# A change to a kernel

A Trainium2 kernel in raw Bass. Each change is traced through the code before it is run; then its result is given, and at the end why.

## The inputs

From the reference program:

~~~python
D_MODEL = 1024
BATCH = 1
SEQ = 256
DEPTH = 2
MEM_LEN = 256
EPS = 1e-6
RW_HEAD = 64
RW_HEADS = D_MODEL // RW_HEAD
RW_DECAY_LORA = 64
RW_AAA_LORA = 64
RW_MV_LORA = 32
RW_GN_EPS = 64e-5
GDN_HEAD = 128
GDN_HEADS = D_MODEL // GDN_HEAD
GDN_CONV = 4
GDN_CHUNK = 64
MLA_HEADS = 8
MLA_HEAD = D_MODEL // MLA_HEADS
MLA_Q_RANK = 256
MLA_KV_RANK = 256
IDX_HEADS = 8
IDX_HEAD = 64
TOPK_MAX = 256
Q_BLOCK = 128
XA_HEADS = 4
XA_HEAD = D_MODEL // XA_HEADS
D_FF = 2816
N_EXPERTS = 8
TOP_K = 2
D_FF_EXPERT = 3584
N_DENSE = (DEPTH + 1) // 2
N_MOE = DEPTH // 2
A_SPLITS = (D_MODEL, D_MODEL, D_MODEL, RW_DECAY_LORA, RW_AAA_LORA)
B_SPLITS = (3 * D_MODEL, GDN_HEADS, GDN_HEADS)
C_SPLITS = (MLA_Q_RANK, MLA_KV_RANK, IDX_HEAD, IDX_HEADS)
A_IN = sum(A_SPLITS)
B_IN = sum(B_SPLITS)
C_IN = sum(C_SPLITS)
G_IN = 3 * D_MODEL
D_IN = A_IN + B_IN + C_IN + G_IN
kernel_name = 'hybrid_rwkv7_gdn_dsa_moe_block'
~~~

The reference program's inputs, by name, type and shape:

~~~text
x: float32 [1, 256, 1024]
mem: float32 [1, 256, 1024]
norm_mix: float32 [2, 1024]
w_in: float32 [2, 1024, 9944]
rw_mu: float32 [2, 3200]
rw_w0: float32 [2, 1024]
rw_w2: float32 [2, 64, 1024]
rw_a0: float32 [2, 1024]
rw_a2: float32 [2, 64, 1024]
rw_k_k: float32 [2, 1024]
rw_k_a: float32 [2, 1024]
rw_r_k: float32 [2, 16, 64]
rw_gn_g: float32 [2, 1024]
rw_gn_b: float32 [2, 1024]
rw_v0: float32 [1, 1024]
rw_v1: float32 [1, 1024, 32]
rw_v2: float32 [1, 32, 1024]
gdn_conv: float32 [2, 4, 3072]
gdn_A_log: float32 [2, 8]
gdn_dt_bias: float32 [2, 8]
gdn_norm_g: float32 [2, 128]
mla_q_norm: float32 [2, 256]
mla_w_uq: float32 [2, 256, 1024]
mla_kv_norm: float32 [2, 256]
mla_w_uk: float32 [2, 256, 8, 128]
mla_w_uv: float32 [2, 256, 8, 128]
idx_w_q: float32 [2, 256, 512]
idx_k_g: float32 [2, 64]
idx_k_b: float32 [2, 64]
w_mix_out: float32 [2, 1024, 1024]
mem_norm: float32 [1024]
norm_xattn: float32 [2, 1024]
xa_w_q: float32 [2, 1024, 1024]
xa_w_kv: float32 [2, 1024, 2048]
xa_w_o: float32 [2, 1024, 1024]
norm_ffn: float32 [2, 1024]
ffn_w_gate: float32 [1, 1024, 2816]
ffn_w_up: float32 [1, 1024, 2816]
ffn_w_down: float32 [1, 2816, 1024]
moe_router: float32 [1, 1024, 8]
moe_w_gate: float32 [1, 8, 1024, 3584]
moe_w_up: float32 [1, 8, 1024, 3584]
moe_w_down: float32 [1, 8, 3584, 1024]
final_norm: float32 [1024]
~~~

## The kernel

This version passes the check below. Parts that the changes do not touch are left out, as marked.

~~~python
import itertools
import math
from contextlib import ExitStack
import numpy as np
import concourse.bass as bass
from concourse import mybir
F32 = mybir.dt.float32
F32R = mybir.dt.float32r
ALU = mybir.AluOpType
ACT = mybir.ActivationFunctionType
AX = mybir.AxisListType
P = 128
D = 1024
T = 256
LAYERS = 2
KT = D // P
# ... lines 17 to 26 left out
NE = 8
# ... lines 28 to 31 left out
SLOT = 2048
# ... lines 33 to 77 left out
SEMS = ("in_dma par_dma mem_dma wl_dma slot0 slot1 slot2 slot3 slot4 slot5 weights_used "
        "dve_step act_step norm_ss norm_ms norm_sd rout_dma norm_xn norm_x0 norm_r norm_T feat_ready feat_half x_new "
        "x_hi x_lo mix_hi mix_lo proj_full proj_evac raw_free gate_sig rkv_ready vlow_full vlow vres_full vres_sig vres_done "
# ... lines 81 to 90 left out
class Counter:
# ... lines 92 to 95 left out
    def inc(self, name):
        self.sent[name] = self.sent.get(name, 0) + 1
        self.latest = name
        return self.sems[name], 1
    def last(self):
        return self.sems[self.latest], self._at(self.latest, self.sent[self.latest])
    def need(self, name, k=1, spare=0, view=None):
        n = self.seen[name, view] = self.seen.get((name, view), 0) + k
        return self._at(name, n - spare) if n > spare else None
    def skip(self, name, k, view=None):
        self.seen[name, view] = self.seen.get((name, view), 0) + k
# ... lines 107 to 115 left out
def build(nc, x, mem, consts, params, w_in, w2, a2, v1, v2, w_uq, w_uk, w_uv, w_qI, w_mix, xa_q, xa_kv, xa_o,
          ff_g, ff_u, ff_d, router, me_g, me_u, me_d, final_norm, v_first, out):
    ctx = ExitStack()
    with ctx:
        def sb(name, shape):
            return ctx.enter_context(nc.sbuf_tensor(name, shape, F32))
        S = {n: ctx.enter_context(nc.semaphore(n)) for n in SEMS}
# ... lines 123 to 128 left out
        RINGF = MIX_SLOTS * SLOT + 27 * TAPS
# ... lines 130 to 132 left out
        gates = sb("gates", [P, TT, NE])
# ... lines 134 to 136 left out
        yacc = sb("yacc", [P, KT, T])
        MIXF = 28608
        NORM_AT = 16384
        arena = sb("arena", [P, MIXF])
        arena_end = nc.sbuf_base
# ... lines 142 to 148 stand in the diff
        mix_lo = [nc.alloc_sbuf_tensor_at(f"mix_lo{i}", [P, SLOT], F32R, offset=ring_end - 4 * (RINGF - i * SLOT)) for i in range(MIX_SLOTS)]
        def view(buf, start, *shape):
            v = buf[:, start:start + math.prod(shape)]
            names = "abcd"[:len(shape)]
            if len(shape) > 1:
                v = v.rearrange(f"p ({' '.join(names)}) -> p {' '.join(names)}", **dict(zip(names, shape)))
            return v
        def area(*shape):
            nonlocal at
            v = view(arena, at, *shape)
            at += math.prod(shape)
            assert at <= MIXF
            return v
        yflat = yacc[:, :, :].rearrange("p a b -> p (a b)")
        xn = view(arena, NORM_AT, TT, D)
        sqj = view(arena, NORM_AT + TT * D, D)
# ... lines 165 to 170 stand in the diff
        gate_rw = tmp[:, 8:16, :]
        lora, vlo = area(T), area(T)
        vf_at = at
        ZR, BKt, Vad, GA, GB, XT = (area(4, 4, P) for _ in range(6))
        vfirst = view(arena, vf_at, KT, T)
# ... lines 176 to 182 left out
        X1, BK, VV = view(yflat, 0, 4, P), view(yflat, 512, 8, P), view(yflat, 1536, 4, P)
# ... lines 184 to 187 left out
        gbt = view(arena, 22 * T, TT, 16)
# ... lines 189 to 198 left out
        gVU, gW = area(2, 4, P), view(arena, ab_at, 4, T)
# ... lines 200 to 208 left out
        gt_b = view(arena, inv_at, 10, T)
        kq_b, dec_b = view(arena, ab_at, TT, 2, P), view(arena, ab_at + 512, TT, P)
# ... lines 211 to 224 left out
        wI = view(rtmp, 0, TT, 8)
# ... lines 226 to 235 left out
        gate_ml = area(KT, T)
# ... lines 237 to 239 left out
        def parts(*shape):
            a = area(math.prod(shape)).bitcast(mybir.dt.bfloat16)
            return [view(a, i * math.prod(shape), *shape) for i in range(2)]
# ... lines 243 to 249 left out
        xtok = view(area(2 * D).bitcast(BF16), 0, 2, TT, D)
        pick = view(area(TT * T).bitcast(BF16), 0, 2, TT, T)
        ident_b = area(P // 2).bitcast(BF16)
        gpick, GT = area(TT, T), area(TT, T)
        xg = view(area(2 * KT * T).bitcast(BF16), 0, 2, 2, KT, T)
        sil = view(yflat, 0, 4, 2, T)
        yT = view(arena, NORM_AT, KT, T)
# ... lines 257 to 264 left out
        def b4(ap, n=4):
            return ap.unsqueeze(1).to_broadcast([ap.shape[0], n, ap.shape[1]])
        def bk(i, lo=0, w=512):
            return bank[i][:, lo:lo + w]
# ... lines 269 to 450 left out
        def _(sp):
# ... lines 452 to 454 left out
            def load(chunk, slots, rounds=0):
# ... lines 456 to 458 left out
                landed[s] += 16 * sum(1 + (src.shape[-1] < shape[1]) for _, shape, src, _, _ in chunk)
                mix_due.append(landed[s])
                for col, shape, src, p0, np_ in chunk:
                    dst = slot_ap(s)[p0:p0 + np_, col:col + math.prod(shape)].rearrange("p (k n) -> p k n", k=shape[0])
                    sp.dma_start(dst[:, :, 0:src.shape[-1]], src).then_inc(S[f"slot{s}"], 16)
                    if src.shape[-1] < shape[1]:
                        sp.dma_start(dst[:, :, src.shape[-1]:], src).then_inc(S[f"slot{s}"], 16)
# ... lines 466 to 479 left out
            for l in range(LAYERS):
# ... lines 481 to 498 left out
                if l == 0:
                    for ch in ffn_chunks(ff_g[0], ff_u[0], ff_d[0], FF):
                        b = ring_free(0, base)
                        for _, shape, src, _, _ in ch:
                            sp.dma_start(view(ring, b * FFN_SLOT, *shape), src).then_inc(S[f"slot{b}"], 16)
            def load_moe(chunks):
                for dst, src in chunks:
                    b = ring_free(1, base)
                    sp.dma_start(dst(b), src).then_inc(S[f"slot{b}"], 16)
# ... lines 508 to 523 left out
        def _(pe):
# ... lines 525 to 528 left out
            def tr(o, i_):
                return tr_(o, i_, C("ident")[0:i_.shape[0], 0:i_.shape[0]])
            held = [False]
            def release(i):
                if owed[0] and not held[0]:
                    i.then_inc(S["weights_used"], owed[0])
                    owed[0] = 0
            def chunk(slots):
                s, _ = pe_s.next(slots)
                pe.wait_ge(S[f"slot{s}"], next(mix_seen))
                return slot_ap(s)
            def unread(n, b):
# ... lines 541 to 553 stand in the diff
                    pe.wait_ge(S["proj_evac"], due)
                return bk(7, 0, 256)
            def side_slots(l):
                first = c.seen["proj_evac", None]
                for n, (b, last) in enumerate(side_banks(l)):
                    c.need("proj_evac", 1)
                    if last is None:
                        pe.wait_ge(S["proj_evac"], first)
                    else:
                        pe.wait_ge(S["proj_evac"], first + last + 1)
                    yield bk(b, 0, 256)
            def bank_back(l, k):
                done = sum(n for n, _ in list(side_stretches(l))[:k]) // 4
                used = [n for n, (b, _) in enumerate(side_banks(l)) if b == 3 and n < done]
                pe.wait_ge(S["proj_evac"], side_first[0] + used[-1] + 1)
            def proj(w, ntiles, src, kt=KT):
                for j in range(ntiles):
                    o = proj_slot()
                    for k in range(kt):
                        m = mm(o, w[:, k, j * P:(j + 1) * P], src[:, k, :], start=k == 0, stop=k == kt - 1)
                        if k == 0:
                            release(m)
                        if k == kt - 1:
                            m.then_inc(S["proj_full"], 1)
            def proj_chunks(n, src):
                for _ in range(n):
# ... lines 580 to 586 stand in the diff
                    if rows_due:
                        pe.wait_ge(S["x_hi"], c.need("x_hi", 2))
# ... lines 589 to 595 stand in the diff
                                rows_due = False
                            for k in range(KT):
                                m = mm(o, w[wi][:, k, j * P:(j + 1) * P], (x_hi, x_lo)[xi][:, k, :], start=i == 0 and k == 0, stop=i == 2 and k == KT - 1)
                                if i == 0 and k == 0:
                                    release(m)
                        m.then_inc(S["proj_full"], 1)
                    owed[0] += 1
            def proj_tok(w, src, kt, quarters):
                for t in range(TT):
                    for q in range(quarters):
                        o = proj_slot()
                        for k in range(kt):
                            m = mm(o, src[:, k, t * P:(t + 1) * P], w[:, k, q * 256:(q + 1) * 256], start=k == 0, stop=k == kt - 1)
                            if k == 0:
                                release(m)
                            if k == kt - 1:
                                m.then_inc(S["proj_full"], 1)
            def norm(used=True, spare=0):
                unread(spare, 2)
                for t, done in enumerate(("norm_x0", "norm_xn")):
                    pe.wait_ge(S[done], c.need(done))
                    for k in range(KT):
                        m = tr(bk(4 + k // 2, (k % 2) * 256 + t * P, P), xn[:, t, k * P:(k + 1) * P])
                        if not k and not t:
                            release(m)
# ... lines 621 to 625 left out
            def invert(sets, corners=None):
# ... lines 627 to 632 left out
                for i, (nt, xt_, vu, w) in enumerate(sets):
                    for q in range(4):
                        for h, p_ in enumerate(HALF):
                            m = mm(quarter(bk(2 + i), q)[p_], nt[h][:, q, :], C("eye2")[p_], start=not q, stop=True, skip_group_check=True)
                    m.then_inc(S["inv_F"], 1)
                for i, (nt, xt_, vu, w) in enumerate(sets):
# ... lines 639 to 641 left out
                    mm(straight[:, :, 64:P], C("ident"), b4(C("eye2"), 2), start=True, stop=True, skip_group_check=True)
                    for h, p_ in enumerate(HALF):
                        mm(straight[p_, :, 0:64], C("eye2")[p_], nt[h][:, 0:2], start=False, stop=True, skip_group_check=True)
                for i, (nt, xt_, vu, w) in enumerate(sets):
                    _, crossed = inv_halves(i)
                    pe.wait_ge(S["inv_W"], c.need("inv_W"))
                    mm(crossed[:, :, 64:P], C("ident"), b4(C("eye2"), 2), start=False, stop=True, skip_group_check=True)
                    for h, p_ in enumerate(HALF):
                        m = mm(crossed[HALF[1 - h], :, 0:64], C("eye2")[p_], nt[h][:, 2:4], start=False, stop=True, skip_group_check=True)
                    m.then_inc(S["inv_V"], 1)
                for b in range(LEVELS):
                    last = b == LEVELS - 1
                    for i, (nt, xt_, vu, w) in enumerate(sets):
                        pe.wait_ge(S["inv_VU"], c.need("inv_VU"))
                        pe.wait_ge(S["inv_VX"], c.need("inv_VX"))
                        if not last:
                            for q in range(4):
                                for h, p_ in enumerate(HALF):
                                    m = mm(quarter(bk(2 + i), q)[p_], vu[p_, q, 0:64], w[p_, b % 2, 64 * q:64 * q + 64], start=False, stop=True, skip_group_check=True)
# ... lines 661 to 663 left out
                    for i, (nt, xt_, vu, w) in enumerate(sets):
                        if not last:
                            pe.wait_ge(S["inv_W"], c.need("inv_W"))
                        for q in (0, 2, 1, 3):
                            for h, p_ in enumerate(HALF):
                                m = mm(inv_v(i, q, h)[:, f], w[p_, b % 2, 64 * q:64 * q + 64], vu[p_, q, f], start=False, stop=True, skip_group_check=True)
# ... lines 670 to 672 left out
                if corners is not None:
                    for i, (nt, xt_, vu, w) in enumerate(sets):
                        for k in range(4):
                            m = mm(quarter(bk(2 + i), k)[0:64], xt_[0:64, k, 0:64], C("eye2")[0:64], start=not k, stop=True, skip_group_check=True)
                        m.then_inc(S["inv_F"], 1)
                        for k in range(4):
                            m = mm(quarter(bk(4 + i), k)[0:64], gB[64:P, i, 0, k, :], xt_[64:P, k, 64:P], start=not k, stop=True, skip_group_check=True)
                        m.then_inc(S["inv_V"], 1)
                    yield 0
                    for i in range(len(sets)):
                        pe.wait_ge(S["inv_W"], c.need("inv_W"))
                        pe.wait_ge(S["inv_VU"], c.need("inv_VU"))
                        for k in range(4):
                            m = mm(quarter(bk(2 + i), k)[0:64], gB[0:64, i, 0, k, :], gB[0:64, i, 1, k, :], start=not k, stop=True, skip_group_check=True)
# ... lines 687 to 689 left out
            def dense_beside(chunks, slot, step, src=feat):
                for _ in range(chunks):
                    w = chunk(MIX_SLOTS).rearrange("p (k n) -> p k n", k=KT)
                    for j in range(2):
                        o = slot()
                        for k in range(KT):
# ... lines 696 to 698 left out
                            if k == KT - 1:
                                m.then_inc(S["proj_full"], 1)
# ... lines 701 to 705 left out
            def values_beside():
                for _ in range(4):
                    w = chunk(MIX_SLOTS).rearrange("p (k n) -> p k n", k=KT)
                    for t in range(TT):
                        o = proj_slot()
                        for k in range(KT):
                            m = mm(o, memf[:, k, t * P:(t + 1) * P], w[:, k, :], start=k == 0, stop=k == KT - 1)
                            if k == 0:
                                release(m)
                            if k == KT - 1:
                                m.then_inc(S["proj_full"], 1)
# ... lines 717 to 719 left out
            def gate_and_latent_beside():
# ... lines 721 to 723 left out
                for k in range(KT):
                    m = mm(o, w[:, k * P:(k + 1) * P], feat[:, k, :], start=k == 0, stop=k == KT - 1)
                    if k == 0:
                        release(m)
                    if k == KT - 1:
                        m.then_inc(S["proj_full"], 1)
# ... lines 730 to 732 left out
                for t in range(TT):
                    for k in range(KT):
                        m = mm(o[:, 8 * t:8 * t + 8], feat[:, k, t * P:(t + 1) * P], w[:, 1024 + 8 * k:1032 + 8 * k], start=k == 0, stop=k == KT - 1)
                        if k == KT - 1 and t:
                            m.then_inc(S["proj_full"], 1)
# ... lines 738 to 740 left out
            def gdn_beside(l):
# ... lines 742 to 747 left out
                for k in range(KT):
                    for h in range(2):
                        m = mm(bk(b, h * T, T)[32 * h:32 * h + 8], w[:, k, 8 * h:8 * h + 8], feat[:, k, :], start=k == 0, stop=k == KT - 1)
                        if h == 0 and k == 0:
                            release(m)
                    if k == KT - 1:
                        m.then_inc(S["proj_full"], 1)
# ... lines 755 to 801 left out
                values()
                yield
                pe.wait_ge(S["rw_N"], c.need("rw_N"))
                pe.wait_ge(S["rw_tm"], c.need("rw_tm"))
            def rwkv(l):
                side = gdn_beside(l)
# ... lines 808 to 818 stand in the diff
                proj(w[:, 0:1024].rearrange("p (k n) -> p k n", k=KT), 1, feat)
                owed[0] += 1
                side_first[0] = c.seen["proj_evac", None]
                if l:
                    w = chunk(MIX_SLOTS)
                    pe.wait_ge(S["rkv_ready"], c.need("rkv_ready"))
                    for k in range(KT):
                        m = mm(bk(2, 0, T)[0:32], w[:, 32 * k:32 + 32 * k], rkv[:, 16 + k, :], start=k == 0, stop=k == KT - 1)
                        if k == 0:
                            release(m)
# ... lines 829 to 873 left out
            def recur_rw(g):
# ... lines 875 to 877 left out
                def right(q):
                    for i, h in heads:
                        z, k = HALF[h], HALF[1 - h]
                        m = mm(part(2, i, h), (GA, GB)[h][k, i, q, z], Vad[k, i, q, z], start=not i, stop=True, skip_group_check=True)
                    return m
                right(0).then_inc(S["rc_P1"], 1)
                for q in range(RW_CHUNKS):
# ... lines 885 to 887 left out
                    for i, h in heads:
                        z = HALF[h]
                        m = mm(part(3, i, h), XT[z, i, q, z], Rz[z, i, :], start=not i, stop=True, skip_group_check=True)
# ... lines 891 to 895 left out
                    if more:
                        for i, h in heads:
                            z = HALF[h]
                            m = mm(part(4, i, h), BKt[:, i, q, z], Vad[:, i, q, z], start=not i, stop=True, skip_group_check=True)
# ... lines 900 to 902 left out
                    for i, h in heads:
                        z, r = HALF[h], HALF[1 - h]
                        m = mm(part(5, i, h), Vad[:, i, q, z], (GA, GB)[h][:, i, q, r], start=not i, stop=True, skip_group_check=True)
                    if q:
                        for i, h in heads:
                            z, r = HALF[h], HALF[1 - h]
                            m = mm(part(5, i, h), St[z, i, :], ZR[z, i, q, r], start=False, stop=True, skip_group_check=True)
# ... lines 910 to 1070 left out
            def mla(l, keys):
# ... lines 1072 to 1097 left out
                pe.wait_ge(S["proj_evac"], c.need("proj_evac", 0))
# ... lines 1099 to 1108 left out
            def to_residual(src, merging=False):
                for i in range(4):
# ... lines 1111 to 1116 left out
                    if i in (1, 2):
                        pe.wait_ge(S["x_hi"], c.need("x_hi"))
                        pe.wait_ge(S["x_lo"], c.need("x_lo"))
# ... lines 1120 to 1134 left out
            def xattn(l):
                proj_chunks(1, feat)
                proj_parts(late_hi)
                pe.wait_ge(S["proj_evac"], c.need("proj_evac", 0))
# ... lines 1139 to 1223 left out
            def moe():
                busy = [None]
                width = [pe.shape_register(e) for e in range(2)]
# ... lines 1227 to 1381 left out
        def _(act):
            c = Counter(S)
            sc = nc.scalar
            def norm(src, gain, l, dst, x_new=(0, 0)):
                norm_scale(src, dst is None, x_new)
                if dst is not None:
                    norm_gain(gain, l, dst)
# ... lines 1389 to 1415 left out
            def norm_gain(gain, l, dst):
                for k in range(KT // 2):
# ... lines 1418 to 1420 left out
                    sc.activation(dst[:, k, :], bk(4 + k // 2, (k % 2) * 256, T), ACT.Copy, scale=pc(l, gain, k)).then_inc(*c.inc("feat_ready"))
                c.skip("norm_T", 2)
            nproj = [0]
            def side_evac(dst, src, **kw):
                act.wait_ge(S["proj_full"], c.need("proj_full"))
                act.wait_ge(*c.last())
                sc.activation(dst, src, ACT.Copy, **kw).then_inc(*c.inc("proj_evac"))
            def evac(dst, f=ACT.Copy, **kw):
                n = nproj[0] % 2
# ... lines 1430 to 1436 stand in the diff
                sc.activation(x_hi[:, 4 * h:4 * h + 4, :], src[:, 4 * h:4 * h + 4, :], ACT.Copy).then_inc(*c.inc("x_hi"))
            def normed_high():
                rows_high(feat, 0)
                act.wait_ge(S["feat_half"], c.need("feat_half", 4))
                rows_high(feat, 1)
# ... lines 1442 to 1484 left out
            def values_beside():
                for n in range(8):
                    i, t = n // 2, n % 2
                    yield
                    evac(vt_x[:, t, i * 256:(i + 1) * 256])
                    yield
            def side_gates(dst, units, banks=(7,) * KT):
                for j in range(KT):
                    for _ in range(units - 1):
                        yield
                    side_evac(dst[:, j, :], bk(banks[j], 0, T))
                    yield
            def gdn_beside(l):
# ... lines 1498 to 1505 left out
                act.wait_ge(S["proj_full"], c.need("proj_full"))
                for h in range(2):
                    sc.activation(qkv[0:8, 25 + h, 3:3 + T], bk(banks[24], h * T, T)[32 * h:32 * h + 8], ACT.Copy).then_inc(*c.inc("proj_evac" if h else "act_step"))
                yield
                yield from side_gates(gate_rw, 4, banks[25:])
            def gates(dst):
                for i in range(2):
                    act.wait_ge(*c.last())
                    sc.activation(dst[:, 4 * i:4 * i + 4, :], dst[:, 4 * i:4 * i + 4, :], ACT.Sigmoid).then_inc(*c.inc("gate_sig"))
            def front_rw(l, cp):
# ... lines 1516 to 1521 left out
                def turned(dst):
                    act.wait_ge(S["rw_tr"], c.need("rw_tr"))
                    act.wait_ge(*c.last())
                    sc.activation(dst, bk4(6), ACT.Copy).then_inc(*c.inc("rw_tm"))
# ... lines 1526 to 1531 left out
                for p in range(2):
                    act.wait_ge(*c.last())
                    sc.activation(tmp[:, 0 + p, :], bk(0, p * T, T), ACT.Sigmoid, bias=pc(l, "w0", 2 * cp + p)).then_inc(*c.inc("act_step"))
                    act.wait_ge(*c.last())
                    sc.activation(tmp[:, 6 + p, :], bk(1, p * T, T), ACT.Sigmoid, bias=pc(l, "a0", 2 * cp + p)).then_inc(*c.inc("rw_sig" if p else "act_step"))
# ... lines 1537 to 1572 left out
                    act.wait_ge(S["rc_P2"], c.need("rc_P2"))
                    act.wait_ge(*c.last())
                    sc.activation(branch[:, 4 * g:4 * g + 4, 64 * q:64 * q + 64], bk(5, 0, T).rearrange("p (a b) -> p a b", a=4), ACT.Copy).then_inc(*c.inc("rc_Of"))
                    yield
            def rwkv(l):
                for n in range(25):
# ... lines 1579 to 1585 stand in the diff
                        norm_gain("mem_norm", 0, memf)
                        c.skip("feat_half", 4)
                act.wait_ge(S["raw_free"], c.need("raw_free", 0))
                side = gdn_beside(l)
                if l == 0:
                    sc.dma_start(v_first.rearrange("p (a b) -> p a b", a=KT), rkv[:, 16:24, :]).then_inc(S["mem_dma"], 16)
                act.wait_ge(*c.last())
                sc.activation(lora[0:64, :], lora[0:64, :], ACT.Tanh).then_inc(*c.inc("rkv_ready"))
                if l:
# ... lines 1595 to 1598 left out
                    for j in range(KT):
# ... lines 1600 to 1604 left out
                        sc.activation(tmp[:, j % 2, :], bk(4 + j % 2, 0, T), ACT.Sigmoid, bias=pc(l, "v0", j)).then_inc(*c.inc("vres_sig"))
# ... lines 1606 to 1627 left out
                c.skip("raw_free", 24)
# ... lines 1629 to 1641 left out
                gates(gate_rw)
# ... lines 1643 to 1647 left out
            def decays(l):
# ... lines 1649 to 1662 left out
                sc.activation(b8[0:8, :], b_raw, ACT.Sigmoid).then_inc(*c.inc("gd_ab"))
# ... lines 1664 to 1729 left out
            def keys_beside():
                for n in range(KT):
                    yield
                    evac(kf_x[:, n, :])
# ... lines 1734 to 1788 left out
            def mla(l, keys):
# ... lines 1790 to 1798 left out
                for n in range(8):
                    evac(qf[:, n, :], scale=P ** -0.5)
                for n in range(8):
                    evac(kf[:, n, :])
                for n in range(8):
                    evac(vt[:, n // 4, (n % 4) * 256:(n % 4 + 1) * 256])
                for n in range(4):
                    evac(qI[:, n, :])
                for n in range(16):
                    h = n % 8
                    act.wait_ge(S["ix_full"], c.need("ix_full"))
                    due = c.need("ix_free", 1, spare=4)
                    if due is not None:
                        act.wait_ge(S["ix_free"], due)
# ... lines 1813 to 1820 stand in the diff
                normed_high()
                for n in range(8):
                    if n % 2 == 0 and n < 6:
                        mix_high(l, n // 2 - 7, late_hi[n // 2])
                    evac(qf[:, n, :], scale=256 ** -0.5)
                cross()
# ... lines 1827 to 1968 left out
        def _(dve):
# ... lines 1970 to 1982 left out
            def scale_last(t):
                dve.wait_ge(S["norm_ss"], c.need("norm_ss"))
                v.tensor_scalar(small[:, 2 + t:3 + t], small[:, t:t + 1], 1.0 / D, EPS, ALU.mult, ALU.add).then_inc(*c.inc("norm_ms"))
# ... lines 1986 to 1989 left out
            def norm_scale(src):
                dve.wait_ge(S["norm_ss"], c.need("norm_ss", 2))
                v.tensor_scalar(small[:, 2:4], small[:, 0:2], 1.0 / D, EPS, ALU.mult, ALU.add).then_inc(*c.inc("norm_ms"))
# ... lines 1993 to 1998 left out
            def norm_gain(gain, l, dst):
                c.skip("norm_T", 2)
                for k in range(KT // 2, KT):
                    if k % 2 == 0:
                        dve.wait_ge(S["norm_T"], c.need("norm_T"))
                    v.tensor_scalar(dst[:, k, :], bk(4 + k // 2, (k % 2) * 256, T), pc(l, gain, k), None, ALU.mult).then_inc(*c.inc("feat_half"))
                    dve.wait_ge(*c.last())
            def rows_low(src, h):
                dve.wait_ge(S["x_hi"], c.need("x_hi"))
                k = slice(4 * h, 4 * h + 4)
                v.tensor_tensor(x_lo[:, k, :], src[:, k, :], x_hi[:, k, :].bitcast(F32), ALU.subtract).then_inc(*c.inc("x_lo"))
# ... lines 2010 to 2024 left out
            def convs(l):
                for n in range(24):
                    dst = qkv[:, n, 0:T]
                    dve.wait_ge(S["proj_evac"], c.need("proj_evac"))
                    v.tensor_scalar(dst, qkv[:, n + 1, 0:T], pc(l, "conv", n), None, ALU.mult).then_inc(*c.inc("dve_step"))
                    dve.wait_ge(*c.last())
                    for i in range(1, 4):
                        if i == 2:
                            yield
                        v.scalar_tensor_tensor(dst, qkv[:, n + 1, i:i + T], pc(l, "conv", 24 * i + n), dst,
                                                 ALU.mult, ALU.add).then_inc(*c.inc("raw_free" if i == 3 else "dve_step"))
                        dve.wait_ge(*c.last())
                    yield
            def gated(g, first):
                c.skip("proj_evac", KT)
                for i in range(2):
                    t = slice(4 * i, 4 * i + 4)
                    dve.wait_ge(S["gate_sig"], c.need("gate_sig"))
                    v.tensor_tensor(yacc[:, t, :] if first else branch[:, t, :], g[:, t, :], branch[:, t, :], ALU.mult).then_inc(*c.inc("dve_step"))
                    dve.wait_ge(*c.last())
                    if not first:
                        v.tensor_tensor(yacc[:, t, :], yacc[:, t, :], branch[:, t, :], ALU.add).then_inc(*c.inc("dve_step"))
                        dve.wait_ge(*c.last())
            def inverted(sets, corners=False):
                q4 = lambda ap: ap.rearrange("p (a b) -> p a b", a=4)
                c.skip("inv_V", len(sets) if corners else 0)
# ... lines 2051 to 2064 left out
                c.skip("inv_V", len(sets) * (2 if corners else 1))
# ... lines 2066 to 2078 left out
            def front_rw(l, cp):
# ... lines 2080 to 2089 left out
                for p in range(2):
                    v.tensor_scalar(bon[:, p, :], icl[:, p, :], -1.0, pc(l, "k_a", j + p), ALU.add, ALU.mult).then_inc(*c.inc("dve_step"))
                    dve.wait_ge(*c.last())
                v.scalar_tensor_tensor(kx, bon, 1.0, k_, ALU.add, ALU.mult).then_inc(*c.inc("dve_step"))
# ... lines 2094 to 2098 left out
                v.tensor_tensor_scan(cum.rearrange("p a b -> p (a b)"), C("cumask"), sig.rearrange("p a b -> p (a b)"), 0.0, ALU.mult, ALU.add).then_inc(*c.inc("dve_step"))
# ... lines 2100 to 2104 left out
                v.tensor_tensor(k_, bank[0][:, :].rearrange("p (a b) -> p a b", a=2), v_, ALU.mult).then_inc(*c.inc("dve_step"))
                dve.wait_ge(*c.last())
                dve.wait_ge(S["rw_sqrt"], c.need("rw_sqrt"))
                v.tensor_tensor(kk, kk, nrm, ALU.mult).then_inc(*c.inc("dve_step"))
                dve.wait_ge(*c.last())
                v.tensor_tensor(icl, kk, icl, ALU.mult).then_inc(*c.inc("dve_step"))
# ... lines 2111 to 2117 left out
                    v.tensor_tensor(BK[p_, :, za], split(icl, p_), split(cum, p_), ALU.mult).then_inc(*c.inc("dve_step"))
                    dve.wait_ge(*c.last())
                    v.tensor_tensor(BK[p_, :, zb], split(kx, p_), split(cum, p_), ALU.mult).then_inc(*c.inc("dve_step"))
# ... lines 2121 to 2128 left out
                    v.tensor_copy(wc[:, s + p, :], dec_[:, p, 63:T:64]).then_inc(*c.inc("dve_step"))
# ... lines 2130 to 2137 left out
                    dve.wait_ge(*c.last())
                    yield
                    yield
            def rwkv(l):
                pad_raw()
# ... lines 2143 to 2148 stand in the diff
                    dve.wait_ge(*c.last())
                    if n % 2 and n // 2 + 3 < A_CHUNKS:
                        mix_low((n // 2 + 3) % MIX_SLOTS, mix_hi[n // 2 % 3])
                    if not l and n == 3:
                        norm_gain("mem_norm", 0, memf)
# ... lines 2154 to 2156 left out
                if l:
                    dve.wait_ge(S["mem_dma"], 48)
                    for j in range(KT):
                        d = tmp[:, 2 + j % 2, :]
                        v.tensor_tensor(d, vfirst[:, j, :], rkv[:, 16 + j, :], ALU.subtract).then_inc(*c.inc("dve_step"))
                        dve.wait_ge(*c.last())
                        dve.wait_ge(S["vres_sig"], c.need("vres_sig"))
                        v.tensor_tensor(d, d, tmp[:, j % 2, :], ALU.mult).then_inc(*c.inc("dve_step"))
                        dve.wait_ge(*c.last())
                        v.tensor_tensor(rkv[:, 16 + j, :], rkv[:, 16 + j, :], d, ALU.add).then_inc(*c.inc("vres_done"))
# ... lines 2167 to 2171 left out
                for g in range(2):
# ... lines 2173 to 2180 left out
                    woven(inverted([rw_set(i, i) for i in range(2)]), b, conv, 0, skip=2)
# ... lines 2182 to 2184 left out
                c.skip("proj_evac", 1)
                b2 = lambda n: bank[n][:, :].rearrange("p (a b) -> p a b", a=2)
                for i in range(4):
                    o, m = branch[:, 2 * i:2 * i + 2, :], tmp[:, 2 * i:2 * i + 2, :]
                    dve.wait_ge(S["gn_m"], c.need("gn_m"))
                    v.scalar_tensor_tensor(o, b2(GN_BANK[i]), -1.0 / 64, o, ALU.mult, ALU.add).then_inc(*c.inc("dve_step"))
# ... lines 2191 to 2193 left out
                for i in range(4):
                    dve.wait_ge(S["gn_m"], c.need("gn_m"))
                    v.tensor_scalar(tmp[:, 2 * i:2 * i + 2, :], b2(GN_BANK[i]), 1.0 / 64, GN_EPS, ALU.mult, ALU.add).then_inc(*c.inc("gn_var"))
                    dve.wait_ge(*c.last())
                for i in range(4):
                    o = branch[:, 2 * i:2 * i + 2, :]
                    dve.wait_ge(S["gn_sd"], c.need("gn_sd"))
                    v.tensor_tensor(o, o, tmp[:, 2 * i:2 * i + 2, :], ALU.mult).then_inc(*c.inc("dve_step"))
                    dve.wait_ge(*c.last())
                    for j in (2 * i, 2 * i + 1):
                        v.tensor_scalar(branch[:, j, :], branch[:, j, :], pc(l, "gn_g", j), pc(l, "gn_b", j), ALU.mult, ALU.add).then_inc(*c.inc("dve_step"))
                        dve.wait_ge(*c.last())
                    v.tensor_tensor(o, o, rkv[:, 8 + 2 * i:10 + 2 * i, :], ALU.add).then_inc(*c.inc("gn_y" if i == 3 else "dve_step"))
                    dve.wait_ge(*c.last())
                dve.wait_ge(S["gd_abs"], c.need("gd_abs"))
                v.tensor_tensor(ab[0:8, 2, :], ab[0:8, 2, :], ab[0:8, 3, :], ALU.add).then_inc(*c.inc("dve_step"))
                dve.wait_ge(*c.last())
                v.tensor_scalar(ab[0:8, 2, :], ab[0:8, 2, :], small[0:8, 8:9], -1.0, ALU.mult, ALU.mult).then_inc(*c.inc("dve_step"))
                dve.wait_ge(*c.last())
                for t in range(TT):
                    s = slice(t * P, t * P + P)
                    v.tensor_tensor_scan(g8[0:8, s], C("ones")[0:8, :], ab[0:8, 2, s], 0.0, ALU.mult, ALU.add).then_inc(*c.inc("gd_g" if t else "dve_step"))
                    dve.wait_ge(*c.last())
                gated(gate_rw, True)
            def recur_rw(g):
# ... lines 2219 to 2224 left out
                for q in range(RW_CHUNKS):
# ... lines 2226 to 2230 left out
                    if q < RW_CHUNKS - 1:
                        dve.wait_ge(S["rc_S"], c.need("rc_S"))
                        if q:
                            v.tensor_tensor(Stmp, q4(4), Sst[q % 2], ALU.add).then_inc(*c.inc("dve_step"))
# ... lines 2235 to 2240 left out
            def front_gd(l, heads, bufs):
                t2 = lambda ap: ap.rearrange("p (a b) -> p a b", a=2)
                gt, kq, dec, (b_bc, b_ss, b_kk, b_tr) = bufs
                for h in heads:
# ... lines 2245 to 2247 left out
                        v.tensor_scalar(dec[:, t, :], bk(b_bc, t * P, P), gbt[:, t, h:h + 1], 0.0, ALU.subtract, ALU.min).then_inc(*c.inc("dve_step"))
                        dve.wait_ge(*c.last())
                    v.tensor_scalar(small[:, 24 + h:25 + h], gbt[:, 0, h:h + 1], -1.0, bk(b_bc, P - 1, 1), ALU.mult, ALU.add).then_inc(*c.inc("gd_dif"))
# ... lines 2251 to 2255 left out
                    v.tensor_tensor(gt[:, 3, :], k_, gt[:, 7, :], ALU.mult).then_inc(*c.inc("dve_step"))
                    dve.wait_ge(*c.last())
                    v.scalar_tensor_tensor(kq[:, :, 1, :], t2(q_), P ** -0.5, t2(gt[:, 6, :]), ALU.mult, ALU.mult).then_inc(*c.inc("dve_step"))
# ... lines 2259 to 2271 left out
                v.tensor_copy(gbt, bk(4, 0, 32).rearrange("p (a b) -> p a b", a=2)).then_inc(*c.inc("dve_step"))
# ... lines 2273 to 2285 left out
            def head_norm(l, pairs):
                t2 = lambda ap: ap.rearrange("p (a b) -> p a b", a=2)
                dve.wait_ge(S["gr_Of"], c.need("gr_Of", 2))
                for i in pairs:
# ... lines 2290 to 2294 left out
                    v.tensor_scalar(gt[:, 2:4, :], t2(bk(2)), 1.0 / P, EPS, ALU.mult, ALU.add).then_inc(*c.inc("gt_ms"))
# ... lines 2296 to 2308 left out
                        v.tensor_tensor(gR, src, bk4(0), ALU.subtract).then_inc(*c.inc("dve_step"))
# ... lines 2310 to 2325 left out
            def attention(heads, masked, merge):
                neg = negm.rearrange("p a b -> p (a b)")
                def largest(h):
                    dve.wait_ge(S["at_L"], c.need("at_L"))
                    if masked:
                        v.tensor_tensor(Lm[:, h % 2, :], bk(2 + h % 2), neg, ALU.add).then_inc(*c.inc("dve_step"))
# ... lines 2332 to 2372 left out
            def mla(l):
                dve.wait_ge(S["proj_evac"], c.need("proj_evac", 6))
# ... lines 2375 to 2377 left out
                v.scalar_tensor_tensor(kI, bk(3, 0, T), -1.0 / 64, kI, ALU.mult, ALU.add).then_inc(*c.inc("dve_step"))
# ... lines 2379 to 2382 left out
                v.tensor_scalar(mt[:, 4, :], bk(3, T, T), 1.0 / 64, EPS, ALU.mult, ALU.add).then_inc(*c.inc("ml_ms"))
                dve.wait_ge(*c.last())
                v.tensor_scalar(mt[:, 0:2, :], bk(2).rearrange("p (a b) -> p a b", a=2), 1.0 / 256, EPS,
                                  ALU.mult, ALU.add).then_inc(*c.inc("ml_ms"))
# ... lines 2387 to 2392 left out
                v.tensor_scalar(kI, kI, pc(l, "kI_b"), None, ALU.add).then_inc(*c.inc("kI_n"))
# ... lines 2394 to 2402 left out
                c.skip("proj_evac", 44)
                for n in range(16):
# ... lines 2405 to 2410 left out
                    else:
                        v.scalar_tensor_tensor(score[:, qt, :], rl[n % 4], w_, score[:, qt, :], ALU.mult, ALU.add).then_inc(*c.inc("ix_free"))
                        dve.wait_ge(*c.last())
                v.tensor_tensor(score, score, C("fill").rearrange("p (a b) -> p a b", a=2), ALU.add).then_inc(*c.inc("dve_step"))
# ... lines 2415 to 2418 left out
                        dve.wait_ge(*c.last())
                        v.match_replace(score[:, qt, :], m8, score[:, qt, :], TAKEN).then_inc(*c.inc("dve_step"))
                        dve.wait_ge(*c.last())
                v.tensor_scalar(negm, score, (FILL + TAKEN) / 2, -1.0, ALU.is_le, ALU.add).then_inc(*c.inc("dve_step"))
                dve.wait_ge(*c.last())
# ... lines 2424 to 2432 stand in the diff
                    v.tensor_tensor(yacc[:, h, :], yacc[:, h, :], gate_ml[:, h, :], ALU.add).then_inc(*c.inc("merged"))
                    dve.wait_ge(*c.last())
                attention(8, True, merge)
            def residual(l, first):
                for h in range(2):
# ... lines 2438 to 2441 left out
                    for t in range(TT):
                        dve.wait_ge(S["mix_full"], c.need("mix_full"))
                        o = xt[:, t, h * 512:(h + 1) * 512]
                        v.tensor_tensor(o, bk(4 + 2 * h + t), o, ALU.add).then_inc(*c.inc("x_new"))
# ... lines 2446 to 2454 left out
            def ffn(steps, e=None, more=False):
# ... lines 2456 to 2471 left out
                for t in range(TT):
                    for h in range(2):
                        o = xt[:, t, h * 512:(h + 1) * 512]
                        if e is None:
                            v.tensor_tensor(o, bk(4 + 2 * t + h), o, ALU.add).then_inc(*c.inc("x_new"))
                        else:
                            v.scalar_tensor_tensor(o, bk(4 + 2 * t + h), gates[:, t, bass.ds(e, 1)], o, ALU.mult, ALU.add
                                                   ).then_inc(*c.inc("x_new"))
                dve.wait_ge(*c.last())
            def route():
                lg = small[:, 48:64].rearrange("p (a b) -> p a b", a=2)
                s1, s2, cum, l2 = (view(rtmp, 16 * i, 2, 8) for i in range(4))
                dve.wait_ge(S["rt_full"], c.need("rt_full"))
                v.tensor_copy(lg, bk(3, 0, 16).rearrange("p (a b) -> p a b", a=2)).then_inc(*c.inc("dve_step"))
                dve.wait_ge(*c.last())
                def first_max(src, m, s):
                    v.tensor_reduce(m, src, AX.X, ALU.max).then_inc(*c.inc("dve_step"))
                    dve.wait_ge(*c.last())
                    v.tensor_tensor(s, src, m.unsqueeze(2).to_broadcast([P, TT, NE]), ALU.is_equal).then_inc(*c.inc("dve_step"))
                    dve.wait_ge(*c.last())
                    for t in range(TT):
                        v.tensor_tensor_scan(cum[:, t, :], C("ones")[:, 0:NE], s[:, t, :], 0.0, ALU.mult, ALU.add).then_inc(*c.inc("dve_step"))
                        dve.wait_ge(*c.last())
                    v.scalar_tensor_tensor(s, cum, 1.0, s, ALU.is_equal, ALU.mult).then_inc(*c.inc("dve_step"))
# ... lines 2496 to 2498 left out
                v.scalar_tensor_tensor(l2, s1, -1e30, lg, ALU.mult, ALU.add).then_inc(*c.inc("dve_step"))
# ... lines 2500 to 2502 left out
                v.tensor_tensor(mk, s1, s2, ALU.add).then_inc(*c.inc("mo_m"))
# ... lines 2504 to 2509 left out
                v.tensor_scalar(p2, e2, 1.0, None, ALU.add).then_inc(*c.inc("dve_step"))
# ... lines 2511 to 2513 left out
                v.tensor_tensor(p2, e2, p1, ALU.mult).then_inc(*c.inc("dve_step"))
                dve.wait_ge(*c.last())
                v.tensor_tensor(s1, s1, p1.unsqueeze(2).to_broadcast([P, TT, NE]), ALU.mult).then_inc(*c.inc("dve_step"))
                dve.wait_ge(*c.last())
                v.tensor_tensor(s2, s2, p2.unsqueeze(2).to_broadcast([P, TT, NE]), ALU.mult).then_inc(*c.inc("dve_step"))
                dve.wait_ge(*c.last())
                v.tensor_tensor(gates[:, :, :], s1, s2, ALU.add).then_inc(*c.inc("dve_step"))
# ... lines 2521 to 2536 left out
            def moe():
# ... lines 2538 to 2548 left out
                def scattered(e, r, o=7):
# ... lines 2550 to 2552 left out
                    v.tensor_tensor(x_, bk(o), x_, ALU.add).then_inc(S["mo_x"], 1)
# ... lines 2554 to 2684 left out
~~~

## The check

Each version is built for the chip and then run in the instruction-level simulator with its race detector on. The run must end, and the outputs must be finite and agree with the reference within bounds. A version can fail by a data race, a semaphore race, a deadlock, NaN or inf, wrong values, a read of memory that it has not written, or a refusal by the build. The simulator fills memory that was never written with NaN and refuses most reads of bytes that still belong to an earlier tile.

## Change 1, to the kernel above

~~~diff
--- before.py
+++ after.py
@@ -142,7 +142,8 @@
         at = 0
         def rounded(name, start):
             return nc.alloc_sbuf_tensor_at(name, [P, SLOT], F32R, offset=arena_end - 4 * (MIXF - start))
-        x_hi, x_lo = (rounded(n, start).rearrange("p (a b) -> p a b", a=KT) for n, start in (("x_hi", 23552), ("x_lo", 26560)))
+        x_both = nc.alloc_sbuf_tensor_at("x_both", [P, 2 * SLOT], F32R, offset=arena_end - 4 * (MIXF - 24512))[:, :].rearrange("p (a b) -> p a b", a=KT)
+        x_hi, x_lo = x_both[:, :, 0:T], x_both[:, :, T:2 * T]
         mix_hi = [rounded(f"mix_hi{i}", start) for i, start in enumerate((19456, 21504, 12800))]
         late_hi = [nc.alloc_sbuf_tensor_at("late_hi0", [P, SLOT], F32R, offset=ring_end - 4 * (RINGF - 6 * SLOT))]
         late_hi += [rounded(f"late_hi{i + 1}", start) for i, start in enumerate((17208, 14128))]
@@ -165,6 +166,7 @@
         rkv = area(24, T)
         qkv = view(ring, MIX_SLOTS * SLOT, 27, TAPS)
         raw = qkv[:, 0:4]
+        raw_parts = view(arena, 24 * T, 4, 2 * T)
         branch = rkv[:, 0:KT, :]
         BASE = at
         tmp = area(16, T)
@@ -541,13 +543,13 @@
                 for _ in range(n):
                     mm(bk(b), C("ident"), C("cumask"), start=True, stop=True)
             nproj, side_first = [0], [0]
-            def proj_slot():
+            def proj_slot(width=T):
                 n = nproj[0] % 2
                 nproj[0] += 1
                 due = c.need("proj_evac", 1, spare=2)
                 if due is not None:
                     pe.wait_ge(S["proj_evac"], due)
-                return bk(n, 0, 256)
+                return bk(n, 0, width)
             def side_slot():
                 due = c.need("proj_evac", 1, spare=1)
                 if due is not None:
@@ -580,7 +582,7 @@
                     w = chunk(MIX_SLOTS).rearrange("p (k n) -> p k n", k=KT)
                     proj(w, 2, src)
                     owed[0] += 1
-            def proj_parts(highs, rows_due=True):
+            def proj_parts(highs, rows_due=True, wide=False):
                 for high in highs:
                     s = pe_s.pos % MIX_SLOTS
                     chunk(MIX_SLOTS)
@@ -589,7 +591,21 @@
                     pe.wait_ge(S["mix_lo"], c.need("mix_lo"))
                     w = [a[:, :].rearrange("p (k n) -> p k n", k=KT) for a in (high, mix_lo[s])]
                     for j in range(2):
-                        o = proj_slot()
+                        o = proj_slot(2 * T if wide else T)
+                        if wide:
+                            if rows_due:
+                                pe.wait_ge(S["x_lo"], c.need("x_lo", 2))
+                                rows_due = False
+                            for k in range(KT):
+                                if k == KT - 1:
+                                    mm(o[:, 0:T], w[1][:, k, j * P:(j + 1) * P], x_hi[:, k, :], start=False, stop=False, skip_group_check=True)
+                                m = mm(o, w[0][:, k, j * P:(j + 1) * P], x_both[:, k, :], start=k == 0, stop=k == KT - 1, skip_group_check=True)
+                                if k == 0:
+                                    release(m)
+                                if k < KT - 1:
+                                    mm(o[:, 0:T], w[1][:, k, j * P:(j + 1) * P], x_hi[:, k, :], start=False, stop=False, skip_group_check=True)
+                            m.then_inc(S["proj_full"], 1)
+                            continue
                         for i, (wi, xi) in enumerate(((0, 0), (1, 0), (0, 1))):
                             if rows_due and i == 2:
                                 pe.wait_ge(S["x_lo"], c.need("x_lo", 2))
@@ -808,11 +824,11 @@
                 proj_chunks(1, feat)
                 highs = [mix_hi[n % 3] for n in range(A_CHUNKS)]
                 if l:
-                    proj_parts(highs[1:])
+                    proj_parts(highs[1:], wide=True)
                 else:
-                    proj_parts(highs[1:2])
+                    proj_parts(highs[1:2], wide=True)
                     norm(False)
-                    proj_parts(highs[2:], False)
+                    proj_parts(highs[2:], False, wide=True)
                     pe.wait_ge(S["feat_ready"], c.need("feat_ready", 4))
                     pe.wait_ge(S["feat_half"], c.need("feat_half", 4))
                 w = chunk(MIX_SLOTS)
@@ -1430,7 +1446,7 @@
                 nproj[0] += 1
                 act.wait_ge(S["proj_full"], c.need("proj_full"))
                 act.wait_ge(*c.last())
-                sc.activation(dst, bk(n, 0, 256) if dst.shape[-1] != 8 else
+                sc.activation(dst, bk(n, 0, dst.shape[-1]) if dst.shape[-1] != 8 else
                   bk(n, 0, 16).rearrange("p (a b) -> p a b", a=2), f, **kw).then_inc(*c.inc("proj_evac"))
             def rows_high(src, h):
                 act.wait_ge(*c.last())
@@ -1579,7 +1595,7 @@
                     due = c.need("raw_free", 1, spare=4)
                     if due is not None:
                         act.wait_ge(S["raw_free"], due)
-                    evac(raw[:, n % 4, 3:259])
+                    evac(raw_parts[:, n % 4, :] if 2 <= n < 24 else raw[:, n % 4, 3:259])
                     if n % 2 and n // 2 + 3 < A_CHUNKS:
                         mix_high(l, n // 2 + 3)
                     if not l and n == 3:
@@ -1813,8 +1829,7 @@
                     act.wait_ge(*c.last())
                     sc.activation(rl[n % 4], bk(2 + h % 4, 0, 256), ACT.Relu).then_inc(*c.inc("ix_rl"))
                 for n in range(8):
-                    evac(gate_ml[:, n, :])
-                gates(gate_ml)
+                    evac(gate_ml[:, n, :], ACT.Sigmoid)
                 sc.preload_act_table_set("natural_log_exp_and_others")
                 attention(8, 1, True, values_beside())
             def xattn(l):
@@ -2143,6 +2158,9 @@
                 for n in range(25):
                     dst = rkv[:, n, :] if n < 24 else lora
                     dve.wait_ge(S["proj_evac"], c.need("proj_evac"))
+                    if 2 <= n < 24:
+                        v.tensor_tensor(raw[:, n % 4, 3:259], raw_parts[:, n % 4, 0:T], raw_parts[:, n % 4, T:2 * T], ALU.add).then_inc(*c.inc("dve_step"))
+                        dve.wait_ge(*c.last())
                     v.tensor_tensor(dst, raw[:, n % 4, 2:258], raw[:, n % 4, 3:259], ALU.subtract).then_inc(*c.inc("dve_step"))
                     dve.wait_ge(*c.last())
                     v.scalar_tensor_tensor(dst, dst, pc(l, "mu", n), raw[:, n % 4, 3:259], ALU.mult, ALU.add).then_inc(*c.inc("raw_free"))
@@ -2424,9 +2442,9 @@
                 v.scalar_tensor_tensor(negm, negm, 1e30, C("fill").rearrange("p (a b) -> p a b", a=2), ALU.mult, ALU.add).then_inc(*c.inc("dve_step"))
                 dve.wait_ge(*c.last())
                 c.skip("at_Of", 8 * l)
-                c.skip("proj_evac", KT)
-                dve.wait_ge(S["gate_sig"], c.need("gate_sig", 2))
                 def merge(h):
+                    if not h:
+                        dve.wait_ge(S["proj_evac"], c.need("proj_evac", KT))
                     dve.wait_ge(S["at_Of"], c.need("at_Of"))
                     v.tensor_tensor(gate_ml[:, h, :], gate_ml[:, h, :], branch[:, h, :], ALU.mult).then_inc(*c.inc("dve_step"))
                     dve.wait_ge(*c.last())
~~~

### Trace

1. Hunks in order:
- `x_hi` (arena words 23552..25600) and `x_lo` (26560..28608) become interleaved halves of `x_both`, 24512..28608.
- `raw_parts` is new: arena 6144..8192, four slots of 512 words.
- `proj_slot` takes a width, so bank 0 or 1 may be lent whole.
- `proj_parts` gains a wide path: two matmuls per k.
- `rwkv` on PE asks for wide on every split chunk.
- `evac` reads `dst.shape[-1]` columns.
- ACT evacuates tiles 2..23 to `raw_parts`.
- `gate_ml` gets its Sigmoid in `evac`; `gates(gate_ml)` goes.
- DVE adds the two halves into `raw`.
- DVE `mla` drops `skip("proj_evac", KT)` and the `gate_sig` wait; `merge(0)` waits on `proj_evac`.

2. Bounds and type of `x_both`. It holds 2·2048 = 4096 words from 24512, so it ends at 28608 = MIXF, exactly the arena's end. The rearrangement with a=8 gives [P, 8, 512]. `x_hi` is columns 0..255 and `x_lo` 256..511 of each row, both F32R. Writers `rows_high` and `rows_low` use slices `[:, 4h:4h+4, :]`, legal three-dimensional patterns. The bitcast keeps the element size. Both halves are written under the new names before PE reads them.

3. Does `x_both` meet a live neighbour? `mix_hi[1]` ends at 23552 and `mix_hi[0]` at 21504. `mix_hi[2]` is 12800..14848, and `xn` with `sqj` is 16384..19456. The late buffers end at 16176 and 19256. The six RWKV areas start at 10240 + 512 = 10752 and end at 10752 + 12288 = 23040. None reaches 24512. The newly taken words are 25600..26560. Later areas used by MLA and cross attention are allocated in omitted lines, so this overlap cannot be settled there; no printed line shows one.

4. Wide arithmetic. For k=0, `mm(o, w[0], x_both[:, 0, :], start=True)` writes all 512 columns, one bank, the permitted maximum. It clears the bank's bits and sets them on all 512 columns. Then `w[1]` times `x_hi` adds to columns 0..255. Trips k=1..6 add both products. At k=7 the `w[1]` product comes first and the wide one carries `stop=True` and `m`. Columns 0..255 hold hi·hi + lo·hi, and 256..511 hold hi·lo. The sum is the former three-term product. The Trainium skill's PSUM page says bits govern addition per column, so the narrower adds inside the wide group are sound.

5. Waits for wide. `rows_due` first waits `x_hi` by 2, then the wide block waits `x_lo` by 2 before its first matmul, which reads both. For layer 0, chunk 1 does this and the later call passes False positionally, with `wide=True` by keyword; no count is doubled. `continue` stays inside the j loop, so `owed[0] += 1` still runs after both tiles. `release(m)` is at k=0. The `proj_full` increment is on the final matmul, and PE matmuls complete in program order.

6. Bank reuse. Tile n takes bank n%2 and waits until evacuation n-2 is done, through `spare=2`. ACT reads 512 columns and increments `proj_evac` only at completion. `norm(False)` uses banks 4 to 7, so the now occupied upper halves of 0 and 1 are not touched by its printed transposes.

7. Tile numbering. PE issues `proj_chunks(1, feat)` as tiles 0,1 narrow. Eleven chunks follow as tiles 2..23 wide, with 3·1024/128 = 24 tiles in twelve chunks. `proj(..., 1, feat)` is tile 24, narrow. ACT and DVE both test `2 <= n < 24`. The definition of `A_CHUNKS` is omitted, but its use with `n // 2` and 24 tiles fits 12.
- n=0: `raw` slot 0, 256 columns.
- n=2: `raw_parts` slot 2, 512 columns.
- n=23: slot 3, 512 columns.
- n=24: `raw` slot 0, 256 columns.

8. Can ACT overwrite a `raw_parts` slot too early? At n=6 it waits for `raw_free` 3 above the loop's base, meaning tile 2 is finished. The increment is on DVE's final operation for the tile, after the new add and its wait. At n=24 it waits for tile 20, whose DVE writes to `raw` slot 0 are complete. The two buffers share one counter safely.

9. DVE neighbours. The `proj_evac` wait precedes the add, and `dve.wait_ge(*c.last())` separates it from the subtract that reads `raw`. Only columns 3..258 are rewritten, leaving the zero pad in column 2. Both inputs are SBUF and start at partition 0, so the quadrant hazard is absent.

10. `raw_parts` is `tmp[:, 0:8]`. Is that memory busy? ACT's first write to `tmp` in layer 1, the `vres_sig` sigmoid, follows `c.need("raw_free", 0)`, which stands at all 25 tiles. DVE's own writes follow its loop. `vfirst` starts at 10752 and is clear. Before the loop, the tile data depends on the preceding layer's finished residual and norm.

11. `evac` width. Printed destinations end in 256 or 512; the special 8 has its own branch. A former non-8 destination had to match 256 columns, so unchanged ones still read the same range.

12. Gate change. ACT loses two `gate_sig` increments and DVE loses `need("gate_sig", 2)`, which balances. Each Sigmoid reads PSUM and writes its `gate_ml` slice, then increments `proj_evac`. No in-place read remains, so the missing ACT waits cost nothing.

13. Does `merge(0)` wait for the right evacuations? DVE counts 6, then skips 44, then needs 8. The printed ACT evacuations before the gates are 8+8+8+4 = 28; the other 16 are not accounted for in print. They may be key and other side evacuations around omitted lines. Were some of them later ones, such as `values_beside`, this wait would reach too far and could stall. The old order, `skip(44)` then `skip(KT)` directly beside the `gate_sig` wait, fits the gates being the last eight. The total is unchanged, and `merge` is called for h=0 once. Whether `attention` moves this counter first lies partly in omitted lines.

14. Weighing. The wide sum, its slots and its waits close on printed lines. The riskiest new access is ACT's write to a reused `raw_parts` slot, closed by `act.wait_ge(S["raw_free"], due)`. Residual doubts are words 25600..26560 in the attention phases, which would be a race or wrong values, and the 44-count, which would be a deadlock. Neither follows from printed code, so the forecast is a pass.

Verdict before the run: it passes the check (chance of passing: 77 in 100).

### Result

The version deadlocked.

~~~text
DeadlockException: Deadlock detected!
simulate(): machine quiescent with 37 timeline(s) still parked — deadlock:
  Core 0: DVE waits for ACT, ACT waits for DVE.
  Core 0: DVE is stuck at I-35900 (EventSemaphore, just before kernel.py:2449): proj_evac (Sem129) is 118 and must be >
~~~

## Trying a fix

Step 13 named this fault: its `values_beside` case is likely the real one. DVE, stuck before line 2449, sees `proj_evac` at 118, likely 116 plus two value evacuations; the threshold is cut off. `merge(0)` must ask eight fewer, with the counted total kept.

~~~diff
--- before.py
+++ after.py
@@ -2445,5 +2445,5 @@
                 def merge(h):
                     if not h:
-                        dve.wait_ge(S["proj_evac"], c.need("proj_evac", KT))
+                        dve.wait_ge(S["proj_evac"], c.need("proj_evac", KT, spare=KT))
                     dve.wait_ge(S["at_Of"], c.need("at_Of"))
                     v.tensor_tensor(gate_ml[:, h, :], gate_ml[:, h, :], branch[:, h, :], ALU.mult).then_inc(*c.inc("dve_step"))
~~~

With `spare=KT` the wait stops at the last gate evacuation, while the counter still advances by eight for later phases. The eight later increments come from ACT in order, so they are ordered after the counted ones. If the omitted sixteen are not eight keys and eight values, the wait is too early and races. Arena words 25600..26560 in the later phases were not all reached by the failed run and remain the larger risk; a pass is still likelier. Chance of passing: 77 in 100.

The patched version passed the check.

The pass fits the cause: with `spare=KT` the wait stops eight lower and the total stays. It cures the fault and gives up no part of the change; head 0 still waits for all eight gates, as the removed `gate_sig` wait did. Where the keys are evacuated was a guess at left-out lines. Another split of the sixteen need not have made the wait too early, as the try said: with more of them issued after the gates it would have been too late. The wide path and the joined buffer were not tested alone, and the patched version was not run on a chip.

## Why change 1 failed

The deciding rule is the code's counter arithmetic: `need` adds its k to all that earlier `need` and `skip` calls on that name counted, whichever tiles were meant. Before the change `skip` only moved the count, and the `gate_sig` wait guarded the gates.

A chip would be expected to hang too (not run): the Trainium skill's page on debugging hangs names unsatisfiable semaphore waits as a cause of hangs.

The trace in hindsight. Step 13 reached the right line and closed it wrongly. It stated that the old order "fits the gates being the last eight", inferring this only from `skip(KT)` standing beside the `gate_sig` wait. It even named `values_beside` as the danger, but did not count it. Its remark that the other 16 "are not accounted for in print" left out two printed groups: the 8 gates and the 8 of `keys_beside` make 16, and bring 28 to 44.

The printed generators and loops give 28 + 8 gates + 8 in `keys_beside` + 8 in `values_beside` = 52, exactly 44 + KT. The call that runs `keys_beside` is left out, but ACT hands `values_beside()` to `attention` directly after the gates, so the last eight of the 52 are values. DVE therefore waited before `merge(0)` for all eight values, which ACT evacuates during attention. The body of ACT's `attention` is left out, but the message gives the other half of the circle: "ACT waits for DVE".

Step 12's balance of `gate_sig` is right, but it said nothing about which `proj_evac` increments the replacement wait selects. Step 14 then listed "the 44-count, which would be a deadlock" as a residual doubt and dismissed it as not following from printed code. The patched version keeps the buffer and wide-matmul lines as the change wrote them, and it passed.

To carry over. When a skip on a shared counter is turned into a wait, identify which producer's increments that skip stood for, by listing the producer's increments in issue order. Check that none of the increments waited for depends on a step that the waiting engine takes only after the wait.
